# Re-timing of the mixer phases: placement of the late u projections, width and eviction pace of the output projection, weight prefetch depth

A Trainium2 kernel in Tile, reviewed for correctness before it was run.

## The reference

~~~python
import math
import jax, jax.numpy as jnp
from jax import lax
import numpy as np
D_MODEL = 2048
BATCH = 1
SEQ = 256
DEPTH = 2
DEC_BATCH = 8
DEC_SEQ = 4
PAST_LEN = 2048
PAGE_SIZE = 128
S5_WIDTH = D_MODEL // 2
CONV_WIDTH = D_MODEL - S5_WIDTH
S5_GROUP_CH = 16
S5_GROUPS = S5_WIDTH // S5_GROUP_CH
S5_STATE = 64
IN_COLS = S5_WIDTH + 2 * CONV_WIDTH
CONV_K = 31
D_FF = (11 * D_MODEL) // 4
FFN_K = 3
PE_DIM = 256
LN_EPS = 1e-5
DT_MIN = 1e-3
DT_MAX = 1e-1
ALPHA = (2.0 * DEPTH) ** 0.25
BETA = (8.0 * DEPTH) ** -0.25
kernel_name = "hymba_s5_conformer_convffn_deepnorm_step"
def _ln(x, g, b):
    xf = x.astype(jnp.float32)
    mu = xf.mean(-1, keepdims=True)
    var = jnp.square(xf - mu).mean(-1, keepdims=True)
    y = (xf - mu) * lax.rsqrt(var + LN_EPS) * g.astype(jnp.float32) + b.astype(jnp.float32)
    return y.astype(x.dtype)
def _causal_dwconv(x, buf, w, b):
    k = w.shape[0]
    c = x.shape[-1]
    xp = jnp.concatenate([buf.astype(x.dtype), x], axis=1)
    y = lax.conv_general_dilated(xp, w.astype(x.dtype)[:, None, :], window_strides=(1,), padding='VALID',
                                 dimension_numbers=('NWC', 'WIO', 'NWC'), feature_group_count=c)
    return y + b.astype(x.dtype), xp[:, xp.shape[1] - (k - 1):]
def _cplx_combine(e1, e2):
    a1r, a1i, b1r, b1i = e1
    a2r, a2i, b2r, b2i = e2
    ar = a1r * a2r - a1i * a2i
    ai = a1r * a2i + a1i * a2r
    br = a2r * b1r - a2i * b1i + b2r
    bi = a2r * b1i + a2i * b1r + b2i
    return (ar, ai, br, bi)
def _s5(u, h0_re, h0_im, lam_re, lam_im, log_dt, b_re, b_im, c_re, c_im, d):
    n, t, _ = u.shape
    f32 = jnp.float32
    uf = u.astype(f32).reshape(n, t, S5_GROUPS, S5_GROUP_CH)
    lr = lam_re.astype(f32)
    li = lam_im.astype(f32)
    dt = jnp.exp(log_dt.astype(f32))[:, None]
    mag = jnp.exp(lr * dt)
    ab_re = mag * jnp.cos(li * dt)
    ab_im = mag * jnp.sin(li * dt)
    num_re = ab_re - 1.0
    num_im = ab_im
    den = lr * lr + li * li
    q_re = (num_re * lr + num_im * li) / den
    q_im = (num_im * lr - num_re * li) / den
    br = b_re.astype(f32)
    bi = b_im.astype(f32)
    bb_re = q_re[..., None] * br - q_im[..., None] * bi
    bb_im = q_re[..., None] * bi + q_im[..., None] * br
    bu_re = jnp.einsum('ntgh,gph->ntgp', uf, bb_re)
    bu_im = jnp.einsum('ntgh,gph->ntgp', uf, bb_im)
    h0r = h0_re.astype(f32)
    h0i = h0_im.astype(f32)
    bu_re = bu_re.at[:, 0].add(ab_re * h0r - ab_im * h0i)
    bu_im = bu_im.at[:, 0].add(ab_re * h0i + ab_im * h0r)
    a_re = jnp.broadcast_to(ab_re, bu_re.shape)
    a_im = jnp.broadcast_to(ab_im, bu_im.shape)
    _, _, h_re, h_im = lax.associative_scan(_cplx_combine, (a_re, a_im, bu_re, bu_im), axis=1)
    y = (jnp.einsum('ghp,ntgp->ntgh', c_re.astype(f32), h_re)
         - jnp.einsum('ghp,ntgp->ntgh', c_im.astype(f32), h_im)
         + d.astype(f32) * uf)
    return y.reshape(n, t, S5_WIDTH), h_re[:, -1], h_im[:, -1]
def _layer(x, p, h0_re, h0_im, conv_buf, ffn_buf, lw):
    (w_in, s5_lam_re, s5_lam_im, s5_log_dt, s5_b_re, s5_b_im, s5_c_re, s5_c_im, s5_d, s5_w_glu,
     conv_w, conv_b, conv_ln_g, conv_ln_b, w_out, ln1_g, ln1_b,
     ffn_w_up, ffn_conv_w, ffn_conv_b, ffn_w_down, ln2_g, ln2_b,
     pe_w, pe_w_gate, ln3_g, ln3_b) = lw
    z = x @ w_in
    u = z[..., :S5_WIDTH]
    cv = z[..., S5_WIDTH:S5_WIDTH + CONV_WIDTH]
    cg = z[..., S5_WIDTH + CONV_WIDTH:]
    y5, h_re, h_im = _s5(u, h0_re, h0_im, s5_lam_re, s5_lam_im, s5_log_dt,
                         s5_b_re, s5_b_im, s5_c_re, s5_c_im, s5_d)
    g5 = jax.nn.gelu(y5.astype(x.dtype))
    s5_out = g5 * jax.nn.sigmoid(g5 @ s5_w_glu)
    c = cv * jax.nn.sigmoid(cg)
    c, new_conv = _causal_dwconv(c, conv_buf, conv_w, conv_b)
    c = jax.nn.silu(_ln(c, conv_ln_g, conv_ln_b))
    mix = jnp.concatenate([s5_out, c], axis=-1) @ w_out
    x = _ln(ALPHA * x + mix, ln1_g, ln1_b)
    hup = x @ ffn_w_up
    hup, new_ffn = _causal_dwconv(hup, ffn_buf, ffn_conv_w, ffn_conv_b)
    gate, val = jnp.split(hup, 2, axis=-1)
    x = _ln(ALPHA * x + (jax.nn.silu(gate) * val) @ ffn_w_down, ln2_g, ln2_b)
    e = p @ pe_w
    x = _ln(ALPHA * x + jax.nn.sigmoid(x @ pe_w_gate) * e, ln3_g, ln3_b)
    return x, h_re, h_im, new_conv, new_ffn
def setup_inputs(seed: int = 0) -> dict:
    key = jax.random.key(seed)
    ks = jax.random.split(key, 48)
    f32 = jnp.float32
    nrm = lambda k, s: jax.random.normal(k, s, f32)
    L = DEPTH
    n_idx = jnp.arange(S5_STATE, dtype=f32)
    inp = {}
    inp['x_prompt'] = nrm(ks[0], (BATCH, SEQ, D_MODEL))
    inp['x_sample'] = nrm(ks[1], (DEC_BATCH, DEC_SEQ, D_MODEL))
    inp['state_s5_re'] = 0.3 * nrm(ks[2], (L, DEC_BATCH, S5_GROUPS, S5_STATE))
    inp['state_s5_im'] = 0.3 * nrm(ks[3], (L, DEC_BATCH, S5_GROUPS, S5_STATE))
    inp['cache_conv'] = 0.5 * nrm(ks[4], (L, DEC_BATCH, CONV_K - 1, CONV_WIDTH))
    inp['cache_ffn_conv'] = nrm(ks[5], (L, DEC_BATCH, FFN_K - 1, 2 * D_FF))
    inp['p_prompt'] = nrm(ks[6], (L, BATCH, SEQ, PE_DIM))
    inp['p_sample'] = nrm(ks[7], (L, DEC_BATCH, DEC_SEQ, PE_DIM))
    inp['w_in'] = nrm(ks[8], (L, D_MODEL, IN_COLS)) * D_MODEL ** -0.5
    inp['s5_lam_re'] = -0.5 + 0.01 * nrm(ks[9], (L, S5_GROUPS, S5_STATE))
    inp['s5_lam_im'] = math.pi * n_idx + 0.01 * nrm(ks[10], (L, S5_GROUPS, S5_STATE))
    inp['s5_log_dt'] = jax.random.uniform(ks[11], (L, S5_GROUPS), f32, math.log(DT_MIN), math.log(DT_MAX))
    inp['s5_b_re'] = nrm(ks[12], (L, S5_GROUPS, S5_STATE, S5_GROUP_CH)) * (2 * S5_GROUP_CH) ** -0.5
    inp['s5_b_im'] = nrm(ks[13], (L, S5_GROUPS, S5_STATE, S5_GROUP_CH)) * (2 * S5_GROUP_CH) ** -0.5
    inp['s5_c_re'] = nrm(ks[14], (L, S5_GROUPS, S5_GROUP_CH, S5_STATE)) * (2 * S5_STATE) ** -0.5
    inp['s5_c_im'] = nrm(ks[15], (L, S5_GROUPS, S5_GROUP_CH, S5_STATE)) * (2 * S5_STATE) ** -0.5
    inp['s5_d'] = nrm(ks[16], (L, S5_GROUPS, S5_GROUP_CH))
    inp['s5_w_glu'] = nrm(ks[17], (L, S5_WIDTH, S5_WIDTH)) * S5_WIDTH ** -0.5
    inp['conv_w'] = nrm(ks[18], (L, CONV_K, CONV_WIDTH)) * CONV_K ** -0.5
    inp['conv_b'] = 0.01 * nrm(ks[19], (L, CONV_WIDTH))
    inp['conv_ln_g'] = 1.0 + 0.02 * nrm(ks[20], (L, CONV_WIDTH))
    inp['conv_ln_b'] = 0.01 * nrm(ks[21], (L, CONV_WIDTH))
    inp['w_out'] = nrm(ks[22], (L, D_MODEL, D_MODEL)) * D_MODEL ** -0.5 * BETA
    inp['ln1_g'] = 1.0 + 0.02 * nrm(ks[23], (L, D_MODEL))
    inp['ln1_b'] = 0.01 * nrm(ks[24], (L, D_MODEL))
    inp['ffn_w_up'] = nrm(ks[25], (L, D_MODEL, 2 * D_FF)) * D_MODEL ** -0.5
    inp['ffn_conv_w'] = nrm(ks[26], (L, FFN_K, 2 * D_FF)) * FFN_K ** -0.5
    inp['ffn_conv_b'] = 0.01 * nrm(ks[27], (L, 2 * D_FF))
    inp['ffn_w_down'] = nrm(ks[28], (L, D_FF, D_MODEL)) * D_FF ** -0.5 * BETA
    inp['ln2_g'] = 1.0 + 0.02 * nrm(ks[29], (L, D_MODEL))
    inp['ln2_b'] = 0.01 * nrm(ks[30], (L, D_MODEL))
    inp['pe_w'] = nrm(ks[31], (L, PE_DIM, D_MODEL)) * PE_DIM ** -0.5 * BETA
    inp['pe_w_gate'] = nrm(ks[32], (L, D_MODEL, D_MODEL)) * D_MODEL ** -0.5
    inp['ln3_g'] = 1.0 + 0.02 * nrm(ks[33], (L, D_MODEL))
    inp['ln3_b'] = 0.01 * nrm(ks[34], (L, D_MODEL))
    return inp
def reference(x_prompt, x_sample, state_s5_re, state_s5_im, cache_conv, cache_ffn_conv, p_prompt, p_sample,
              w_in, s5_lam_re, s5_lam_im, s5_log_dt, s5_b_re, s5_b_im, s5_c_re, s5_c_im, s5_d, s5_w_glu,
              conv_w, conv_b, conv_ln_g, conv_ln_b, w_out, ln1_g, ln1_b,
              ffn_w_up, ffn_conv_w, ffn_conv_b, ffn_w_down, ln2_g, ln2_b,
              pe_w, pe_w_gate, ln3_g, ln3_b):
    nb = x_prompt.shape[0]
    xp = x_prompt
    xs = x_sample
    zero_h = jnp.zeros((nb, S5_GROUPS, S5_STATE), jnp.float32)
    zero_conv = jnp.zeros((nb, CONV_K - 1, CONV_WIDTH), x_prompt.dtype)
    zero_ffn = jnp.zeros((nb, FFN_K - 1, 2 * D_FF), x_prompt.dtype)
    p_re, p_im, p_cv, p_ff = [], [], [], []
    s_re, s_im, s_cv, s_ff = [], [], [], []
    for i in range(DEPTH):
        lw = (w_in[i], s5_lam_re[i], s5_lam_im[i], s5_log_dt[i], s5_b_re[i], s5_b_im[i], s5_c_re[i], s5_c_im[i],
              s5_d[i], s5_w_glu[i], conv_w[i], conv_b[i], conv_ln_g[i], conv_ln_b[i], w_out[i], ln1_g[i], ln1_b[i],
              ffn_w_up[i], ffn_conv_w[i], ffn_conv_b[i], ffn_w_down[i], ln2_g[i], ln2_b[i],
              pe_w[i], pe_w_gate[i], ln3_g[i], ln3_b[i])
        xp, hr, hi, cvb, ffb = _layer(xp, p_prompt[i], zero_h, zero_h, zero_conv, zero_ffn, lw)
        p_re.append(hr); p_im.append(hi); p_cv.append(cvb); p_ff.append(ffb)
        xs, hr, hi, cvb, ffb = _layer(xs, p_sample[i], state_s5_re[i], state_s5_im[i],
                                      cache_conv[i], cache_ffn_conv[i], lw)
        s_re.append(hr); s_im.append(hi); s_cv.append(cvb); s_ff.append(ffb)
    return (xp, xs,
            jnp.stack(p_re), jnp.stack(p_im), jnp.stack(p_cv), jnp.stack(p_ff),
            jnp.stack(s_re), jnp.stack(s_im), jnp.stack(s_cv), jnp.stack(s_ff))
_drawn_inputs = setup_inputs
def setup_inputs(seed=0):
    import zlib
    import numpy as np
    out = dict(_drawn_inputs(seed))
    spreads = {}
    factors = {'s5_lam_re': 16.666,
     'conv_b': 8.0,
     'conv_ln_g': 8.0,
     'conv_ln_b': 37.47,
     'ln1_b': 3.839,
     'ffn_conv_b': 8.0,
     'ln2_b': 3.711,
     'ln3_b': 3.852,
     's5_c_re': 5.025,
     's5_c_im': 5.053,
     's5_w_glu': 2.711}
    for name, (base, spread) in spreads.items():
        noise = np.random.default_rng([zlib.crc32(name.encode()), seed]).standard_normal(out[name].shape)
        drawn = base * np.exp(spread * noise) if base else spread * noise
        out[name] = __import__('jax').numpy.asarray(drawn.astype(out[name].dtype))
    for name, factor in factors.items():
        out[name] = (out[name] * factor).astype(out[name].dtype)
    return out
~~~

## The kernel before

This version passed the check below.

Parts that the change does not touch are left out, as marked.

~~~python
from contextlib import ExitStack
import concourse.bass as bass
import concourse.tile as tile
from concourse import mybir
from concourse.masks import make_identity
F32 = mybir.dt.float32
F32R = mybir.dt.float32r
I32 = mybir.dt.int32
AF = mybir.ActivationFunctionType
OP = mybir.AluOpType
P = 128
DM = 2048
KD = DM // P
SEQ = 256
NB = 8
NT = 4
TOK = SEQ + NB * NT
DEPTH = 2
GROUPS = 64
ST = 64
CIN = 16
NPAIR = GROUPS // 2
S5C = 8
CVC = 8
CK = 31
FF = 44
FH = (15, 15, 14)
PEK = 2
EPS = 1e-5
ALPHA = (2.0 * DEPTH) ** 0.25
CW = 30 + SEQ + 1
CS = CK - 1 + NT + 1
CBW = CW + NB * CS
STW = CBW - 3
EW = 2 + SEQ + NB * 6
TG = TOK // 3
STEP = 4
NCH = TOK // STEP
UB = 8
SB = 8
SPLIT_AHEAD = 2
RAW_BUFS = 4
SUB_BUFS = 5
LO_BUFS = 4
RATE = (1.05, 0.9)
SETUP_RATE = 3
BANK = 1400.0
TICK = 2
U_LAG = 8000.0
BACK_LAG = 7000.0
LOAD_LAG = 8000.0
PS_LAG = 1500.0
PJ_LAG = 6000.0
Q_LAG = 3000.0
W1 = 8
MEAN = 4
B_LAG = 6000.0
M0_LAG = 8000.0
L0_LAG = 4000.0
LOOK = 1
EV_GAP = 10
NATIVE = 10
U_AT = {1: [4], 2: [5], 5: [6]}
U_END = 7
V_CUT = (6, 9)
PRM = {}
_o = 0
for _n, _w in (("ln1_g", 16), ("ln1_b", 16), ("ln2_g", 16), ("ln2_b", 16),
               ("conv_b", 8), ("conv_ln_g", 8), ("conv_ln_b", 8), ("s5_d", 8),
               ("ffn_conv_w0", 88), ("ffn_conv_w1", 88), ("ffn_conv_w2", 88), ("ffn_conv_b", 88)):
    PRM[_n] = _o
    _o += _w
NPRM = _o
NMIX = PRM["ffn_conv_w0"]
EPARTS = ((0, 1), (2, 3, 4, 5), (6, 7), (8, 9), (10, 11, 12, 13), (14, 15))
def _order(mat, ms, ks, g):
    ms, ks = list(ms), list(ks)
    out = [(mat, k, m) for k in ks for m in ms[:g]]
    for m in ms[g:]:
        out += [(mat, k, m) for k in ks]
    return out
def layer_phases():
    ph = [("u0", _order("w_in", range(4), range(KD), 4))]
    for j in range(CVC):
        ph.append((f"p{j}", _order("w_in", [8 + j, 16 + j], range(KD), 0)))
        if j in U_AT:
            ph.append((f"v{j}", _order("w_in", U_AT[j], range(KD), 0)))
    ph.append(("vz", _order("w_in", [U_END], range(KD), 0)))
    ph.append(("oc", _order("w_out", range(KD), range(8, KD), 5)))
    ph.append(("g", _order("s5_w_glu", range(8), range(8), 4)))
    ph.append(("os", _order("w_out", range(KD), range(8), 5)))
    for z, ms in enumerate(EPARTS[:3]):
        ph.append((f"e{z}", _order("pe_w", ms, range(PEK), 0)))
    j0 = 0
    for h, n in enumerate(FH):
        ms = [m for j in range(j0, j0 + n) for m in (j, FF + j)]
        ph.append((f"up{h}", _order("ffn_w_up", ms, range(KD), 5 if h == 0 else 0)))
        ks = list(range(j0, j0 + n))
        dn = [("ffn_w_down", k, m) for m in (0, 1) for k in ks[:-2]]
        dn += [("ffn_w_down", k, m) for m in (0, 1) for k in ks[-2:]]
        dn += _order("ffn_w_down", range(2, KD), ks, 0)
        ph.append((f"dn{h}", dn))
        j0 += n
    for z, ms in enumerate(EPARTS[3:]):
        ph.append((f"e{3 + z}", _order("pe_w", ms, range(PEK), 0)))
    ph.append(("pg", _order("pe_w_gate", range(KD), range(KD), 5)))
    return ph
PHASES = layer_phases()
NBLK = sum(len(b) for _, b in PHASES)
NUNIT = NBLK // UB
# ... lines 111 to 128 left out
class Core:
    def __init__(self, tc, a, ctx):
# ... lines 131 to 136 left out
        self.late, self.timed = [], []
        self.evq, self.ev_pos, self.acc_n = [], 0, 0
        self.lz, self.lz_n = None, 0
        self.pos = 0
        self.next_dma = 0
        self.next_hi = 0
# ... lines 143 to 146 left out
    def stream_dma(self, upto):
        upto = min(upto, self.nblk // UB - 1)
        while self.next_dma <= upto:
            u = self.next_dma
            t = self.wp.tile([P, UB * P], F32, tag="wraw", name="wraw", bufs=RAW_BUFS)
# ... lines 152 to 154 left out
    def stream_hi(self, upto):
        upto = min(upto, self.nblk // SB - 1)
        while self.next_hi <= upto:
            s = self.next_hi
            if s < NATIVE:
                self.stream_dma(s)
                self.sub[s] = [self.raw.pop(s)]
                self.next_hi += 1
                self.stream_dma(s + RAW_BUFS - 1)
                continue
            self.stream_dma(s + 1)
            hi = self.wp.tile([P, SB * P], F32R, tag="whi", name="whi", bufs=SUB_BUFS)
            self.nc.scalar.activation(hi, self.raw[s], AF.Copy)
            self.sub[s] = [hi]
            self.next_hi += 1
    def stream_lo(self, upto):
        upto = min(upto, self.nblk // SB - 1)
        while self.next_lo <= upto:
            s = self.next_lo
            self.stream_hi(s)
            if s < NATIVE:
                self.next_lo += 1
                continue
            lo = self.wp.tile([P, SB * P], F32R, tag="wlo", name="wlo", bufs=LO_BUFS)
            self.V.tensor_tensor(lo, self.raw.pop(s), self.sub[s][0].bitcast(F32), OP.subtract)
            self.sub[s].append(lo)
            self.next_lo += 1
            self.stream_dma(s + RAW_BUFS)
    def next_block(self):
        s, o = divmod(self.pos, SB)
        if o == 0:
            ahead = min(SPLIT_AHEAD, s)
            self.stream_hi(s + ahead + 1)
            self.stream_lo(s + ahead)
            self.sub.pop(s - 1, None)
        if o % TICK == 0:
            if s < NATIVE:
                self.need(2 * s + o // 4)
            self.tick()
        self.pos += 1
        return [w[:, o * P:(o + 1) * P] for w in self.sub[s]]
    def start(self, gen, rate):
        b = [gen, rate, 0.0]
        self.bg.append(b)
        return b
    def defer(self, n, fn):
        self.late.append([n, fn])
    def at(self, ns, fn):
        self.timed.append((self.pe_t + ns, fn))
    def run_timed(self, force=False):
        for x in list(self.timed):
            if force or x[0] <= self.pe_t:
# ... lines 207 to 211 left out
    def tick(self):
        for x in self.late:
            x[0] -= 1
        while self.late and self.late[0][0] <= 0:
            self.late.pop(0)[1]()
        self.run_timed()
        if self.scan:
            self.scan[2] = min(self.scan[2] + self.rate * (self.pe_t - self.pe_l), BANK)
            while self.scan and self.scan[2] > 0 and self.step(self.scan):
                pass
        self.pe_l = self.pe_t
        for b in list(self.bg):
            if b is self.scan:
                continue
            b[2] = min(b[2] + b[1], 2 * b[1])
            while b[2] > 0 and self.step(b):
                pass
    def step(self, b):
# ... lines 230 to 232 left out
        except StopIteration:
            if b in self.bg:
                self.bg.remove(b)
            if b is self.scan:
                self.scan = None
            return False
        if cost is None:
            return False
        b[2] -= self.dve_t - t if b is self.scan else cost
        return True
    def finish(self, b):
        while b in self.bg:
            self.step(b)
            self.run_timed(True)
    def among(self, gens):
        while gens:
# ... lines 249 to 269 left out
    def need(self, k):
        while self.lz is not None and self.lz_n <= k + LOOK:
            try:
                next(self.lz)
# ... lines 274 to 276 left out
    def acc_tile(self):
        while self.evq and self.evq[0][0] <= self.acc_n - 5:
            self.evict()
        self.acc_n += 1
        return self.ps.tile([P, 512], F32, tag="acc", name="acc", bufs=5)
    def evict(self):
        self.evq.pop(0)[1]()
        self.ev_pos = self.pos
    def sums(self, blocks):
        tot = {}
        for _, k, m in blocks:
            tot[m] = tot.get(m, 0) + 1
        return tot, {m: 0 for m in tot}, {}
    def run(self, blocks, xs, evac, sums=None, wide=False):
        nc = self.nc
        tot, seen, accs = sums or self.sums(blocks)
        k0, pend = blocks[0][1], []
        for _, k, m in blocks:
            if pend and k != k0:
                for out, w, xl in pend:
                    nc.tensor.matmul(out, w, xl, start=False, stop=False)
                pend = []
            w = self.next_block()
            if m not in accs:
                if wide and len(accs) == 4:
                    accs[m] = (1 << 30, self.ps.tile([P, 512], F32, tag="one", name="acc5", bufs=1))
# ... lines 303 to 311 left out
            else:
                xh, xl = xs(k)
                self.pe_t += 400.0
                nc.tensor.matmul(out, w[0], xh, start=first, stop=False)
                if k == k0 and not last and (pend or not seen[m]):
                    nc.tensor.matmul(out, w[1], xh, start=False, stop=False)
                    pend.append((out, w[0], xl))
                else:
                    nc.tensor.matmul(out, w[0], xl, start=False, stop=False)
                    nc.tensor.matmul(out, w[1], xh, start=False, stop=last)
            seen[m] += 1
            if last:
                a, t = accs.pop(m)
                self.evq.append((a, lambda m=m, t=t: evac(m, t[:, :TOK])))
            if self.evq and self.pos - self.ev_pos >= EV_GAP:
                self.evict()
        while self.evq:
            self.evict()
    def strips(self, out, w, x, start, stop):
        for b in range(4):
            c = slice(32 * b, 32 * b + 32)
            self.nc.tensor.matmul(out[c], w[:, c], x, start=start, stop=stop, tile_position=(0, 32 * b))
    def ln_begin(self, n):
        return {"n": n, "i": 0}
    def ln_tile(self, tag, bufs=1):
        return self.lp.tile([P, TOK], F32, tag=tag, name=tag, bufs=bufs)
    def ln_banks(self, st, n):
        if st["n"] != DM:
            return [self.acc_tile() for _ in range(n)]
        t = self.ps.tile([P, 2, 512], F32, tag="two", name="lnp", bufs=1)
        return [t[:, i] for i in range(n)]
    def ln_acc(self, st, v, last=False):
        nc = self.nc
        i = st["i"]
        st["i"] += 1
        if i == 0:
            def mean():
                cps = self.ln_banks(st, 1)[0]
                nc.tensor.matmul(cps[:, :TOK], self.ones_1, v, start=True, stop=True)
                st["c"], st["s1"], st["s2"] = self.ln_tile("ln_c"), self.ln_tile("ln_s1"), self.ln_tile("ln_s2")
                nc.scalar.activation(st["c"], cps[:, :TOK], AF.Copy, scale=1.0 / P)
# ... lines 353 to 359 left out
        def shift():
            if not (last and st.get("pre")):
                self.V.tensor_tensor(v, v, st["c"], OP.subtract)
            st["q"] = self.ln_tile("ln_q", 1)
# ... lines 364 to 372 left out
    def ln_pre(self, st, v, scale=1.0):
        def pre():
            st["pre"] = True
            self.V.scalar_tensor_tensor(v, v, scale, st["c"], op0=OP.mult, op1=OP.subtract)
        self.defer(3, pre)
    def ln_finish(self, st, fill=None, keep=False, subs=()):
        nc = self.nc
        fill = fill or (lambda i: None)
        V = self.V
        full, col = self.ones_d, self.ones_d[:, 0:1]
# ... lines 383 to 392 left out
        stats(0, 1, st["s2"])
        nc.tensor.matmul(b1[:, :TOK], full, st["s1"], start=True, stop=False)
        fill(0)
        stats(1, 0, tail[0])
        nc.tensor.matmul(b1[:, :TOK], full, tail[0], start=False, stop=True)
        stats(1, 1, tail[1])
        q, t, w = [self.lp.tile([TG, 3], F32, tag=f"ln_n{k}", name=f"ln_n{k}", bufs=1) for k in range(3)]
        e = self.lp.tile([TG, 6], F32, tag="ln_ne", name="ln_ne", bufs=1)
        yi = self.lp.tile([TG, 3], I32, tag="ln_ni", name="ln_ni", bufs=1)
        subs = list(subs)
        def sub(n=1):
            while subs and n:
                subs.pop(0)()
                n -= 1
# ... lines 407 to 434 left out
        dg = self.lp.tile([TG, 3, TG], F32, tag="ln_dg", name="ln_dg", bufs=1)
# ... lines 436 to 439 left out
        nc.tensor.matmul(b0[:, 8:8 + TOK], self.ones_1[:TG], dg.rearrange("p z t -> p (z t)"),
                         start=True, stop=True)
        if keep:
            for k, n in (("md", "ln_s1"), ("r", "ln_s2")):
# ... lines 444 to 453 left out
    def split_hi(self, k, src, scale=1.0):
        self.nc.scalar.activation(self.xh[k], src, AF.Copy, scale=scale)
    def split_lo(self, k, src, scale=1.0):
        if scale == 1.0:
            self.V.tensor_tensor(self.xl[k], src, self.xh[k].bitcast(F32), OP.subtract)
        else:
            self.V.scalar_tensor_tensor(self.xl[k], src, scale, self.xh[k].bitcast(F32),
                                                op0=OP.mult, op1=OP.subtract)
    def split_x(self, k, src, scale=1.0):
        self.split_hi(k, src, scale)
        self.split_lo(k, src, scale)
    def xs(self, k):
        self.need(k)
        return self.xh[k], self.xl[k]
    def prm(self, name, i):
        if name in ("ln3_g", "ln3_b"):
# ... lines 470 to 474 left out
    def ln_layer(self, st, which, fill=None):
        nc = self.nc
        early = 2 if which == 3 else 2
        self.ln_finish(st, fill, subs=[lambda m=m: self.ln_sub(st, self.x32[m]) for m in range(early)])
        gb = [(self.prm(f"ln{which}_g", m), self.prm(f"ln{which}_b", m)) for m in range(KD)]
        def norm(m):
            t = self.ln_scale(st, self.x32[m])
            g, b = gb[m]
            nc.scalar.activation(self.xh[m], t, AF.Identity, bias=b, scale=g)
            nc.scalar.activation(self.x32[m], t, AF.Identity, bias=b, scale=g)
        def low(m):
            self.V.tensor_tensor(self.xl[m], self.x32[m], self.xh[m].bitcast(F32), OP.subtract)
        self.lazy(self.pipeline(KD, ((2, norm), (3, low), (0, lambda m: m < early or self.ln_sub(st, self.x32[m])))))
        self.need(-LOOK)
        if fill:
            fill(2)
    def setup(self, mp):
        nc, a = self.nc, self.a
        C = DEPTH * NPAIR
        V = self.V
# ... lines 495 to 508 left out
        MG = 12582912.0
# ... lines 510 to 529 left out
        thr = mp.tile([P, C], F32R, tag="yw", name="thr", bufs=1)
# ... lines 531 to 602 left out
        tp = self.ps.tile([P, 512], F32, tag="one", name="tp", bufs=1)
# ... lines 604 to 625 left out
    def stack_tile(self, mp):
        return mp.tile([P, 4, STW], F32, tag="stack", name="stack", bufs=1)
    def s5(self, l, mp):
        nc, a = self.nc, self.a
        V, G = self.V, nc.gpsimd
        N4 = 4 * NCH
        def once(n, shp):
            return mp.tile(shp, F32, name=n, tag=n, bufs=1)
# ... lines 634 to 641 left out
        H = once("hin", [P, 2, 4, NCH])
# ... lines 643 to 649 left out
        def work(shp):
# ... lines 651 to 655 left out
            t = mp.tile([P, 2 * N4], F32, tag="sw", name="sw", bufs=4)[:, :n]
# ... lines 657 to 659 left out
        def initial():
            hw = mp.tile([P, NPAIR, NB], F32, name="hw", tag="yw")
# ... lines 662 to 671 left out
        def load_b(c, eng):
            bt = mp.tile([P, 4, 2, ST], F32, name="sbt", tag="sbt", bufs=1)
            eng.dma_start(bt, a["s5b"][l, c])
            return bt
        def load_e(c, eng, bt=None):
            bt = bt or load_b(c, eng)
            qb = mp.tile([P, 4, 2, ST], F32, name="sqb", tag="sqb", bufs=1)
# ... lines 679 to 683 left out
        def load_o(c, eng):
            cc = mp.tile([P, 4, 2, CIN], F32, name="scc", tag="scc", bufs=1)
            eng.dma_start(cc, a["s5c"][l][:, 4 * c:4 * c + 4])
            bc = mp.tile([P, 4, 2, CIN], F32, name="sbc", tag="sbc", bufs=1)
            eng.dma_start(bc, a["s5bs"][l][:, 4 * c:4 * c + 4])
            return cc, bc
        def load_u(c):
            us = mp.tile([P, 4, NCH], F32, name="ust", tag="ust", bufs=2)
# ... lines 692 to 708 left out
        def make_o(c, cc, bc):
# ... lines 710 to 739 left out
            kps = self.ps.tile([P, 512], F32, tag="one", name="kps", bufs=1)
# ... lines 741 to 753 left out
            kd = self.dp.tile([P, 7 * 2 * CIN], F32, tag="k_d", name="k_d", bufs=2)
# ... lines 755 to 763 left out
            def back():
                for s in range(4):
                    nc.sync.dma_start(tm[32 * s:32 * s + 32], kw[:, :, (3 - s) * 32:(3 - s) * 32 + P])
                self.at(LOAD_LAG, lambda: state.update(o=c))
            self.at(BACK_LAG, back)
        def tables(c):
            tb = mp.tile([P, 2, N4], I32, tag="stb", name="stb", bufs=1)
# ... lines 771 to 780 left out
            f = tb.bitcast(F32)
            self.at(2500.0, lambda: nc.scalar.activation(f, tb, AF.Sin, scale=6.283185307179586 / 4294967296.0))
            return f
        def inject(us):
            v = self.ps.tile([P, 2, 512], F32, tag="two", name="bu", bufs=1)
            self.pe_t += 1000.0
            for q in range(4):
                for i in range(2):
                    self.strips(v[:, i, q * NCH:(q + 1) * NCH], em[:, q, i], us[:, q], True, True)
            return v
        def scan(c, v, tb):
            shp = [P, 2, N4]
            cosb, sinb = [tb[:, k:k + 1].to_broadcast(shp) for k in range(2)]
            A, B = work(shp), work(shp)
# ... lines 795 to 816 left out
            def final():
# ... lines 818 to 820 left out
                for i in range(2):
                    G.tensor_tensor(f[:, :, i, 1:], f[:, :, i, 1:], Bv[:, i, :, e:], OP.add)
            finals.append(final)
        def project(c, us):
            y = self.ps.tile([P, 512], F32, tag="one", name="y", bufs=1)
            self.pe_t += 1500.0
            for q in range(4):
                o = y[:, q * NCH:(q + 1) * NCH]
                self.strips(o, tm[:, q], us[:, q], True, False)
                self.strips(o, om[:, q, 0], H[:, 0, q], False, False)
                self.strips(o, om[:, q, 1], H[:, 1, q], False, True)
            return y
        def gelu(c, y):
            y5 = mp.tile([P, N4], F32, tag="y5", name="y5", bufs=1)
            w = mp.tile([P, N4], F32, tag="yw", name="yw", bufs=1)
            nc.scalar.activation(w, y[:, :N4], AF.Square)
            nc.scalar.activation(y5, y[:, :N4], AF.Copy)
            self.at(PS_LAG + 1000.0, lambda: state.update(y=False))
            nc.scalar.activation(w, w, AF.Identity, bias=1.0, scale=0.044715)
            yield from self.wait(1500.0)
# ... lines 841 to 844 left out
            d = self.dp.tile([P, 4, NCH], F32, tag="y_d", name="y_d", bufs=2)
# ... lines 846 to 848 left out
            def back():
                for q in range(4):
                    nc.sync.dma_start(u[32 * q:32 * q + 32], dv[:, :, q])
                self.gdone.append((c, self.pe_t + LOAD_LAG))
            self.at(BACK_LAG, back)
        state = {"i": -1, "p": -1, "e": -1, "o": -1, "y": False, "k": False}
        finals = []
        def prep():
            if l == 0:
                yield from self.wait(Q_LAG)
            while l and not self.u_d:
                yield None
            ge = load_e(0, nc.gpsimd, bt0)
            yield from self.wait(L0_LAG if l == 0 else LOAD_LAG)
            go = go0
            for c in range(S5C):
# ... lines 865 to 868 left out
                if c + 1 < S5C:
                    self.at(B_LAG, lambda: nxt.append(load_e(c + 1, nc.sync)))
                yield from make_o(c, *go)
                if c + 1 < S5C:
# ... lines 873 to 895 left out
        def loads():
            for c in range(S5C):
# ... lines 898 to 900 left out
                us[c] = load_u(c)
                self.at(LOAD_LAG, lambda c=c: ready.add(c))
        def tail(c, us):
            yield from self.wait(PJ_LAG)
            while finals:
                finals.pop(0)()
            while state["o"] < c or state["k"]:
                yield None
            state["y"] = True
            y = project(c, us)
            state["p"] = c
# ... lines 912 to 925 left out
    def mixer(self, l, ph):
        nc, a = self.nc, self.a
        V = self.V
        with self.tc.tile_pool(name="mx", bufs=1) as mp:
            self.u32 = [mp.tile([P, TOK], F32, name=f"u32_{c}", tag=f"u32_{c}") for c in range(S5C)]
            cvo = [mp.tile([P, TOK], F32, name=f"cvo_{c}", tag=f"cvo_{c}") for c in range(CVC)]
            self.u_d, self.gdone = {}, []
            scan = self.scan = self.start(self.s5(l, mp), 0.0)
            def ev_u(m, acc):
                t = self.u32[m].rearrange("p (s n) -> p s n", s=STEP)
                nc.scalar.activation(t, acc.rearrange("p (n s) -> p s n", s=STEP), AF.Copy)
                d = self.dp.tile([P, STEP, NCH], F32, tag=f"u_d{m}", name=f"u_d{m}", bufs=1)
                nc.gpsimd.dma_start(d, t)
                self.u_d[m] = (d, self.pe_t + U_LAG)
            self.run(ph["u0"], self.xs, ev_u)
            cst = self.ln_begin(CVC * P)
            stacks, cbuf = {}, {}
            def stack(j):
                cb, d = cbuf.pop(j)
                cw = mp.tile([P, 4, 8, 32], F32, tag="cw", name="cw", bufs=1)
# ... lines 946 to 956 left out
            gsplit = set()
            def split_g(force=False, n=S5C):
                while n and self.gdone and (force or self.gdone[0][1] <= self.pe_t):
                    c = self.gdone.pop(0)[0]
                    self.split_x(c, self.u32[c])
                    gsplit.add(c)
                    n -= 1
            def conv(j):
                st, cw = stacks.pop(j)
                o = self.acc_tile()
                for k in range(8):
                    self.tick()
                    self.pe_t += 500.0
                    for b in range(4):
                        nc.tensor.matmul(o[32 * b:32 * b + 32, :SEQ], cw[:, b, k], st[:, b, 4 * k:4 * k + SEQ],
                                         start=(k == 0), stop=False, tile_position=(0, 32 * b))
                    for b in range(4):
                        nc.tensor.matmul(o[32 * b:32 * b + 32, SEQ:TOK], cw[:, b, k], window(st, b, CW + 4 * k),
                                         start=False, stop=(k == 7), tile_position=(0, 32 * b))
                nc.scalar.activation(cvo[j], o[:, :TOK], AF.Identity, bias=self.prm("conv_b", j))
                self.ln_acc(cst, cvo[j], j == CVC - 1)
            for j in range(CVC):
                cb = mp.tile([P, CBW], F32, tag="cbuf", name="cbuf", bufs=1)
                nc.gpsimd.dma_start(cb, a["convi"][l, j])
                d = self.dp.tile([P, CBW], F32, tag="cb_d", name="cb_d", bufs=2)
                cbuf[j] = (cb, d)
                part = {}
                def ev(m, acc):
                    t = mp.tile([P, TOK], F32, tag="cvt", name="cvt", bufs=3)
# ... lines 986 to 991 left out
                    def glu():
# ... lines 993 to 998 left out
                        nc.gpsimd.dma_start(d, cb)
                        part["done"] = True
                    self.defer(2, glu)
                self.run(ph[f"p{j}"], self.xs, ev)
                if j:
                    conv(j - 1)
                while "done" not in part:
                    self.late.pop(0)[1]()
                stack(j)
                if j in U_AT:
                    self.run(ph[f"v{j}"], self.xs, ev_u)
            vz = ph["vz"]
            vsum = self.sums(vz)
            self.run(vz[:V_CUT[0]], self.xs, ev_u, vsum)
            conv(CVC - 1)
            self.run(vz[V_CUT[0]:V_CUT[1]], self.xs, ev_u, vsum)
            self.flush()
            self.ln_finish(cst, lambda z: z and self.run(vz[V_CUT[1]:], self.xs, ev_u, vsum), keep=True)
            th = {}
            def c_norm(j):
                t = self.ln_scale(cst, cvo[j])
                nc.scalar.activation(cvo[j], t, AF.Identity, bias=self.prm("conv_ln_b", j),
                                     scale=self.prm("conv_ln_g", j))
                nc.scalar.activation(t, cvo[j], AF.Tanh, scale=0.5)
                th[j] = t
            def c_silu(j):
                V.scalar_tensor_tensor(cvo[j], th.pop(j), 1.0, cvo[j], op0=OP.add, op1=OP.mult)
                self.split_hi(8 + j, cvo[j], 0.5)
            self.lazy(self.pipeline(CVC, ((0, lambda j: self.ln_sub(cst, cvo[j])), (1, c_norm), (2, c_silu),
                                          (3, lambda j: self.split_lo(8 + j, cvo[j], 0.5)))))
            def xs_c(k):
                self.need(k - 8)
                return self.xh[k], self.xl[k]
            def ev_c(m, acc):
                V.scalar_tensor_tensor(self.x32[m], self.x32[m], ALPHA, acc, op0=OP.mult, op1=OP.add)
            self.run(ph["oc"], xs_c, ev_c, wide=True)
            def xs_g(k):
                split_g()
                while k not in gsplit:
                    self.step(scan)
                    self.run_timed(True)
                    split_g(True)
                return self.xh[k], self.xl[k]
            def ev_g(m, acc):
                t = mp.tile([P, TOK], F32, tag="cvt", name="gt", bufs=3)
                nc.scalar.activation(t, acc, AF.Tanh, scale=0.25)
                w = mp.tile([P, TOK], F32, tag="cvt", name="gt", bufs=3)
                V.scalar_tensor_tensor(w.rearrange("p (n s) -> p s n", s=STEP),
                                       t.rearrange("p (s n) -> p s n", s=STEP), 1.0,
                                       self.u32[m].rearrange("p (s n) -> p s n", s=STEP), op0=OP.add, op1=OP.mult)
                self.split_x(8 + m, w, 0.25)
            self.run(ph["g"], xs_g, ev_g)
            self.finish(scan)
            self.load_p(l, mp)
            st = self.ln_begin(DM)
            def ev_s(m, acc):
                V.tensor_tensor(self.x32[m], self.x32[m], acc, OP.add)
                self.ln_acc(st, self.x32[m], m == KD - 1)
                if m == 6:
                    self.ln_pre(st, self.x32[KD - 1])
            self.run(ph["os"], lambda k: (self.xh[8 + k], self.xl[8 + k]), ev_s, wide=True)
        return st
    def load_p(self, l, mp):
        nc = self.nc
        self.phi = self.pp.tile([P, PEK, TOK], F32R, name="phi", tag="phi", bufs=1)
        self.plo = self.pp.tile([P, PEK, TOK], F32R, name="plo", tag="plo", bufs=1)
        p32 = mp.tile([P, PEK, TOK], F32, name="p32", tag="sw", bufs=4)
        nc.sync.dma_start(p32, self.a["pt"][l])
        nc.scalar.activation(self.phi, p32, AF.Copy)
        self.V.tensor_tensor(self.plo, p32, self.phi.bitcast(F32), OP.subtract)
    def embed_part(self, ph, z, e):
        self.run(ph[f"e{z}"], lambda k: (self.phi[:, k], self.plo[:, k]),
                 lambda m, acc: self.nc.scalar.activation(e[m % 8], acc, AF.Copy, scale=0.5))
    def ffn(self, l, ph, st, e8):
        nc, a = self.nc, self.a
        V = self.V
        with self.tc.tile_pool(name="ff", bufs=1) as fp:
            self.parf = fp.tile([P, NPRM - NMIX], F32, name="parf", tag="parf")
            nc.sync.dma_start(self.parf, a["prm"][l][:, NMIX:])
            NH = 2 * max(FH)
            ring = [fp.tile([P, EW], F32, name=f"fe{i}", tag=f"fe{i}") for i in range(3)]
# ... lines 1080 to 1082 left out
            hh = [fp.tile([P, TOK], F32R, name=f"hh{i}", tag=f"hh{i}") for i in range(nh)]
            hl = [fp.tile([P, TOK], F32R, name=f"hl{i}", tag=f"hl{i}") for i in range(nh)]
# ... lines 1085 to 1088 left out
            def ev_up(m, acc):
# ... lines 1090 to 1097 left out
                o = fp.tile([P, EW], F32, tag="fo", name="fo", bufs=3)
# ... lines 1099 to 1111 left out
                th = fp.tile([P, EW], F32, tag="fth", name="fth", bufs=3)
# ... lines 1113 to 1120 left out
                V.scalar_tensor_tensor(hl[i], h, 0.5, hh[i].bitcast(F32), op0=OP.mult, op1=OP.subtract)
            self.ln_layer(st, 1, lambda z: self.embed_part(ph, z, e8))
            st = self.ln_begin(DM)
            def ev_d0(m, acc):
                V.scalar_tensor_tensor(self.x32[m], self.x32[m], ALPHA, acc, op0=OP.mult, op1=OP.add)
            def ev_dn(m, acc):
                V.tensor_tensor(self.x32[m], self.x32[m], acc, OP.add)
                if last:
                    self.ln_acc(st, self.x32[m], m == KD - 1)
                    if m == 6:
                        self.ln_pre(st, self.x32[KD - 1])
            j0 = 0
            for h, n in enumerate(FH):
                last = h == len(FH) - 1
                cache = fp.tile([P, NH, NB, 2], F32, name="fcache", tag="fcache")
                nc.sync.dma_start(cache[:, :2 * n], a["ffni"][l][:, j0:j0 + n].rearrange("p j g b t -> p (j g) b t"))
                stage = fp.tile([P, NH, 9, 2], F32, name="fstage", tag="fstage")
                self.run(ph[f"up{h}"], self.xs, ev_up, wide=True)
                nc.gpsimd.dma_start(a["ffno"][l][:, j0:j0 + n].rearrange("p j g b t -> p (j g) b t"), stage[:, :2 * n])
                self.run(ph[f"dn{h}"], lambda k: (hh[k - j0], hl[k - j0]), ev_d0 if h == 0 else ev_dn)
                j0 += n
        return st
# ... lines 1143 to 1145 left out
    def embed(self, l, ph, st, e8):
        nc, a = self.nc, self.a
        V = self.V
        with self.tc.tile_pool(name="pg", bufs=1) as ep:
            e = e8 + [ep.tile([P, TOK], F32, name=f"e{m}", tag=f"e{m}") for m in range(8, KD)]
            self.ln_layer(st, 2, lambda z: self.embed_part(ph, 3 + z, e[8:]))
            st3 = self.ln_begin(DM)
            st3["mean"] = 4
            def ev(m, acc):
                t = ep.tile([P, TOK], F32, tag="et", name="et", bufs=2)
                nc.scalar.activation(t, acc, AF.Tanh, scale=0.5)
                V.scalar_tensor_tensor(t, t, 1.0, e[m], op0=OP.add, op1=OP.mult)
                V.scalar_tensor_tensor(self.x32[m], self.x32[m], 1.0 if m == KD - 1 else ALPHA, t,
                                       op0=OP.mult, op1=OP.add)
                self.ln_acc(st3, self.x32[m], m == KD - 1)
                if m == 6:
                    self.ln_pre(st3, self.x32[KD - 1], ALPHA)
            self.run(ph["pg"], self.xs, ev, wide=True)
        if l + 1 < DEPTH:
            self.ln_layer(st3, 3)
            return
        early = 0
        self.ln_finish(st3, subs=[lambda m=m: self.ln_sub(st3, self.x32[m]) for m in range(early)])
        def out(m):
            t = self.ln_scale(st3, self.x32[m])
            nc.scalar.activation(self.x32[m], t, AF.Identity, bias=self.prm("ln3_b", m), scale=self.prm("ln3_g", m))
            nc.sync.dma_start(a["y"][m], self.x32[m])
        for _ in self.pipeline(KD, ((0, lambda m: m < early or self.ln_sub(st3, self.x32[m])), (1, out))):
            pass
    def build(self):
        nc, tc, a = self.nc, self.tc, self.a
        ctx = self.ctx
        self.pp = ctx.enter_context(tc.tile_pool(name="pp", bufs=1))
        self.wp = ctx.enter_context(tc.tile_pool(name="wp", bufs=1))
        self.lp = ctx.enter_context(tc.tile_pool(name="lp", bufs=1))
        self.ps = ctx.enter_context(tc.tile_pool(name="ps", bufs=1, space=bass.MemoryType.PSUM))
        self.dp = ctx.enter_context(tc.tile_pool(name="dp", bufs=1, space=bass.MemoryType.DRAM))
        pp = self.pp
        self.x32 = [pp.tile([P, TOK], F32, name=f"x32_{k}") for k in range(KD)]
        self.xh = [pp.tile([P, TOK], F32R, name=f"xh_{k}") for k in range(KD)]
        self.xl = [pp.tile([P, TOK], F32R, name=f"xl_{k}") for k in range(KD)]
        self.ones_d = pp.tile([P, P], F32, name="ones_d")
        self.ones_1 = pp.tile([P, P], F32, name="ones_1")
        self.ident = pp.tile([P, P], F32, name="ident")
        self.quart = pp.tile([P, 1], I32, name="quart")
        self.tix = pp.tile([P, NCH], I32, name="tix")
        self.keep = pp.tile([P, NCH], F32, name="keep")
        self.eye = pp.tile([P, 32], F32, name="eye")
        for k in range(KD):
            nc.sync.dma_start(self.x32[k], a["xt"][k])
            if k % 2 and k < 2 * RAW_BUFS:
                self.stream_dma(k // 2)
        nc.vector.memset(self.ones_d, 1.0 / DM)
        nc.vector.memset(self.ones_1, 1.0)
        warm = self.lp.tile([P, 1], F32, tag="warm", name="warm", bufs=1)
# ... lines 1201 to 1209 left out
        for k in (64, 96):
            nc.gpsimd.tensor_tensor(self.eye, self.eye, self.ident[:, k:k + 32], OP.add)
        self.lazy(self.pipeline(KD, ((0, lambda k: self.split_hi(k, self.x32[k])),
                                     (1, lambda k: self.split_lo(k, self.x32[k])))))
        self.ln3 = pp.tile([P, DEPTH, 2, KD], F32, name="ln3")
        nc.sync.dma_start(self.ln3, a["ln3"])
        self.mask2 = pp.tile([P, 2], F32, name="mask2")
        nc.sync.dma_start(self.mask2, a["mask2"])
        C = DEPTH * NPAIR
        self.mag = pp.tile([P, C], F32, name="mag")
        self.aP = pp.tile([P, 2, 4, C], F32, name="aP")
        self.q = pp.tile([P, 2, C], F32, name="q")
        self.fint = pp.tile([P, C], I32, name="fint")
        self.qd = self.dp.tile([C, STEP, 2, P], F32, name="q_d")
        ph = dict(PHASES)
        for l in range(DEPTH):
            self.layer = l
            self.par = pp.tile([P, NMIX], F32, name="par", tag="par", bufs=1)
            nc.sync.dma_start(self.par, a["prm"][l][:, :NMIX])
            st = self.mixer(l, ph)
            with tc.tile_pool(name="e8", bufs=1) as ep:
                e8 = [ep.tile([P, TOK], F32, name=f"e{m}", tag=f"e{m}") for m in range(8)]
                st = self.ffn(l, ph, st, e8)
                self.embed(l, ph, st, e8)
        assert self.pos == self.nblk
def hybrid_kernel(tc, a):
    with tc.manual_schedule(), ExitStack() as ctx:
        Core(tc, a, ctx).build()
def _pack(inp):
# ... lines 1239 to 1251 left out
    o["wts"] = wts.reshape(DEPTH * NUNIT, P, UB * P)
    def feat(xp, xs):
        x = np.concatenate([xp.reshape(SEQ, -1), xs.reshape(NB * NT, -1)], 0)
        return np.ascontiguousarray(x.T)
    o["xt"] = feat(f["x_prompt"], f["x_sample"]).reshape(KD, P, TOK)
    o["pt"] = np.stack([feat(f["p_prompt"][l], f["p_sample"][l]).reshape(PEK, P, TOK).transpose(1, 0, 2)
                        for l in range(DEPTH)])
# ... lines 1259 to 1268 left out
    o["prm"] = prm
    o["ln3"] = np.stack([f[n].reshape(DEPTH, KD, P) for n in ("ln3_g", "ln3_b")], 1).transpose(3, 0, 1, 2)
    def st(v):
        return v.reshape(DEPTH, NPAIR, 2, ST).transpose(2, 3, 0, 1).reshape(P, DEPTH * NPAIR)
# ... lines 1273 to 1302 left out
OUTS = {
    "y": (KD, P, TOK),
    "fin": (DEPTH, P, NPAIR, 2, 9),
    "convo": (DEPTH, CVC, P, CBW),
# ... lines 1307 to 1322 left out
def kernel(**inputs):
# ... lines 1324 to 1328 left out
    for name, v in packed.items():
        arrays[f"in_{name}_dram"] = v
        a[name] = nc.dram_tensor(f"in_{name}_dram", v.shape, F32, kind="ExternalInput").ap()
    for i, (name, shape) in enumerate(OUTS.items()):
        a[name] = nc.dram_tensor(f"out_{i}_dram", shape, F32, kind="ExternalOutput").ap()
# ... lines 1334 to 1338 left out
~~~

## The change

The change re-orders the mixer's matmul work so that the tensor engine has better cover at its thin spots. The `w_in` columns for u tiles 4 and 6 move to other conv trips, and the last u tile is cut so that most of it fills the conv layer norm. The conv half of `w_out` runs four accumulators wide instead of five, which leaves the `one` PSUM bank to the S5 scan. Both `w_out` halves evict every 6 blocks, and the raw-weight DMA is requested one tile later, so that it need not wait for a slot that was only just released.

~~~diff
--- before.py
+++ after.py
@@ -58,12 +58,13 @@
 M0_LAG = 8000.0
 L0_LAG = 4000.0
 LOOK = 1
 EV_GAP = 10
+HALF_GAP = 6
 NATIVE = 10
-U_AT = {1: [4], 2: [5], 5: [6]}
+U_AT = {0: [4], 2: [5], 7: [6]}
 U_END = 7
-V_CUT = (6, 9)
+V_CUT = (0, 4)
 PRM = {}
 _o = 0
 for _n, _w in (("ln1_g", 16), ("ln1_b", 16), ("ln2_g", 16), ("ln2_b", 16),
                ("conv_b", 8), ("conv_ln_g", 8), ("conv_ln_b", 8), ("s5_d", 8),
@@ -85,9 +86,9 @@
         ph.append((f"p{j}", _order("w_in", [8 + j, 16 + j], range(KD), 0)))
         if j in U_AT:
             ph.append((f"v{j}", _order("w_in", U_AT[j], range(KD), 0)))
     ph.append(("vz", _order("w_in", [U_END], range(KD), 0)))
-    ph.append(("oc", _order("w_out", range(KD), range(8, KD), 5)))
+    ph.append(("oc", _order("w_out", range(KD), range(8, KD), 4)))
     ph.append(("g", _order("s5_w_glu", range(8), range(8), 4)))
     ph.append(("os", _order("w_out", range(KD), range(8), 5)))
     for z, ms in enumerate(EPARTS[:3]):
         ph.append((f"e{z}", _order("pe_w", ms, range(PEK), 0)))
@@ -178,9 +179,9 @@
             lo = self.wp.tile([P, SB * P], F32R, tag="wlo", name="wlo", bufs=LO_BUFS)
             self.V.tensor_tensor(lo, self.raw.pop(s), self.sub[s][0].bitcast(F32), OP.subtract)
             self.sub[s].append(lo)
             self.next_lo += 1
-            self.stream_dma(s + RAW_BUFS)
+            self.stream_dma(s + RAW_BUFS - 1)
     def next_block(self):
         s, o = divmod(self.pos, SB)
         if o == 0:
             ahead = min(SPLIT_AHEAD, s)
@@ -286,9 +287,9 @@
         tot = {}
         for _, k, m in blocks:
             tot[m] = tot.get(m, 0) + 1
         return tot, {m: 0 for m in tot}, {}
-    def run(self, blocks, xs, evac, sums=None, wide=False):
+    def run(self, blocks, xs, evac, sums=None, wide=False, gap=EV_GAP):
         nc = self.nc
         tot, seen, accs = sums or self.sums(blocks)
         k0, pend = blocks[0][1], []
         for _, k, m in blocks:
@@ -322,9 +323,9 @@
             seen[m] += 1
             if last:
                 a, t = accs.pop(m)
                 self.evq.append((a, lambda m=m, t=t: evac(m, t[:, :TOK])))
-            if self.evq and self.pos - self.ev_pos >= EV_GAP:
+            if self.evq and self.pos - self.ev_pos >= gap:
                 self.evict()
         while self.evq:
             self.evict()
     def strips(self, out, w, x, start, stop):
@@ -1008,9 +1009,8 @@
                 if j in U_AT:
                     self.run(ph[f"v{j}"], self.xs, ev_u)
             vz = ph["vz"]
             vsum = self.sums(vz)
-            self.run(vz[:V_CUT[0]], self.xs, ev_u, vsum)
             conv(CVC - 1)
             self.run(vz[V_CUT[0]:V_CUT[1]], self.xs, ev_u, vsum)
             self.flush()
             self.ln_finish(cst, lambda z: z and self.run(vz[V_CUT[1]:], self.xs, ev_u, vsum), keep=True)
@@ -1030,9 +1030,9 @@
                 self.need(k - 8)
                 return self.xh[k], self.xl[k]
             def ev_c(m, acc):
                 V.scalar_tensor_tensor(self.x32[m], self.x32[m], ALPHA, acc, op0=OP.mult, op1=OP.add)
-            self.run(ph["oc"], xs_c, ev_c, wide=True)
+            self.run(ph["oc"], xs_c, ev_c, gap=HALF_GAP)
             def xs_g(k):
                 split_g()
                 while k not in gsplit:
                     self.step(scan)
@@ -1055,9 +1055,9 @@
                 V.tensor_tensor(self.x32[m], self.x32[m], acc, OP.add)
                 self.ln_acc(st, self.x32[m], m == KD - 1)
                 if m == 6:
                     self.ln_pre(st, self.x32[KD - 1])
-            self.run(ph["os"], lambda k: (self.xh[8 + k], self.xl[8 + k]), ev_s, wide=True)
+            self.run(ph["os"], lambda k: (self.xh[8 + k], self.xl[8 + k]), ev_s, wide=True, gap=HALF_GAP)
         return st
     def load_p(self, l, mp):
         nc = self.nc
         self.phi = self.pp.tile([P, PEK, TOK], F32R, name="phi", tag="phi", bufs=1)
~~~

## The check

The check is the build for the chip, then a run in the instruction-level simulator with its race detector on. The run must end, and the outputs must be finite and agree with the reference within bounds. The ways it can end:

A. it passes
B. a data race: two accesses to the same memory (SBUF, PSUM or DRAM) that nothing orders, a PSUM bank conflict among them
C. a semaphore race: a wait that different increments can meet, or an increment or clear that is not ordered with a wait and can change what the wait sees
D. deadlock or hang: instructions wait on each other for ever, whether the build finds the cycle, the simulator stops, or the run times out
E. NaN or inf turns up in an output or on the way
F. wrong values: finite, but they differ from the reference by more than the check allows
G. a read of memory that was never written or still holds another tile's data, or an access out of bounds
H. the build refuses the kernel: no space, an operand or instruction that the hardware rules do not allow, or a check of the builder such as low-precision accumulation
I. the chip stops the program with an error

## The review, before the run

**PSUM slots (deadlock), the highest risk.** The tags are `acc` with 5 banks, `one` with 1 and `two` with 2, which makes all eight banks.

- `oc` now groups 4 columns and is not `wide`, so its open sums are four `acc` tiles. Column 4 makes five live tiles. Column 5 opens at block 41, and the gap of 6 in `run` has evicted column 0 by then. No slot is needed before its reader has been emitted.
- `oc` runs while the scan still allocates `kps` and `y` from `one`. Dropping `wide` there removes a contender for that bank.
- `os` stays `wide`, but follows `self.finish(scan)`, so `one` is free.
- The `1 << 30` key at the head of `evq` can hold back forced evictions, so `os` needs counting. Its first five sums end at blocks 36 to 40. With gap 6, evictions fall at 36, 42, 48, 54 and 60, and the `one` tile leaves at 60. Columns 5 to 8 open at 41, 49, 57 and 65. At block 57 the live `acc` tiles are columns 5, 6 and 7. Five are never exceeded, and pressure is lower than with gap 10.

**Split `vz`.** With `V_CUT = (0, 4)`, `conv(7)` takes and reads its `acc` tile first. Four blocks then open the u7 sum, `ln_finish` takes two `acc` tiles, and `vz[4:]` closes the sum with 12 blocks. That is three live tiles.

The deferred `pend` matmul of block 0 is emitted when k becomes 1, inside the first segment, so it is not lost at the cut. In the second segment `seen[m]` is 4 and `pend` is empty, so the plain branch runs. `tot` is shared through `vsum`, so start and stop fall once each. Per the Trainium skill's PSUM page, a starting matmul clears flags over its whole bank, on the quadrants its output touches. The open sum has its own bank, so the norm's starts cannot touch it.

**Weight order.** `PHASES` is built from the same `U_AT` and `_order` that `run` walks. Columns 4, 5, 6 and 7 each appear once, and the block count is unchanged. `v0`, `v2` and `v7` are requested by name under `if j in U_AT`.

**Raw stream.** After the low part of s, tiles s+1 to s+3 are held instead of s+1 to s+4, in 4 buffers. `stream_hi` calls `self.stream_dma(s + 1)` before it reads `self.raw[s]`, so no lookup can miss. At the native boundary, s=8 now requests tile 13 rather than 14, and hi(12) then asks for 13, which exists. This waits less than before. `whi` keeps 5 buffers, and a pending matmul reaches at most 5 blocks back.

**Scan with later u6.** Missing inputs make the generator yield `None`. `xs_g` and `finish` force the timed callbacks. u7 is produced before `oc`, whose 128 blocks advance `pe_t` by about 51 µs, well past `U_LAG`. `split_g` is called only from `xs_g`, so xh[0..7] are not overwritten while `vz` still reads them.

**Conv staging.** `stack(j)` still follows `conv(j-1)`, so the single `stack` and `cw` buffers keep their order. `v7` lies between `stack(7)` and `conv(7)`. With no `v1`, the deferred work of `conv(0)` simply runs in `p2`.

**Deferred layer norm.** `late` is drained from its head, so mean, shift and `pre` keep their order at any gap. The old pace drained about five columns together at the end of `os`, so closer evictions are not new. `ln_pre` there has scale 1.0, so it commutes with adding the accumulator.

**Races, memory, numerics.** There is no new tile, shape or dtype. Every wait that the data needs comes from tracked tile accesses. Each sum keeps its k order and the arithmetic is the same apart from where low-part products fall.

The least trusted place is the scan's hidden waits, now that c=6 can start later and more of it may run in forced mode.

Chances: A 87%, B 2%, C 1%, D 5%, E 1%, F 2%, G 1%, H 1%, I 0%.

Forecast: A.

## The result

The version passed the check. It also gave the right result on a Trainium2 chip.

## An earlier try

An earlier version of this change deadlocked:

~~~text
DeadlockException: Deadlock detected!
Tile kps_3898 (needed by I-3899, InstMatmult from kernel.py::745) is waiting for a slot of tag 'one' of pool 'ps' (bufs=1); all of that tag's slots are held by acc5_3606.
Tile wraw_4048 (needed by I-4049, InstDMACopy from kernel.py::153) is waiting for a slot of tag 'wraw' (without tag= or offset=, a tile's tag is its name) of pool 'wp' (bufs=4); all of that tag's slots are held by wraw_3779, wraw_3820, wraw_3895, wraw_3955.
If the tiles on a line above must be live at the same time, raise bufs= for their tag or give some of them another tag.
  line 1334, in kernel: with tile.TileContext(nc) as tc:
~~~

From that version to this one:

~~~diff
--- before.py
+++ after.py
@@ -81,19 +81,19 @@
         out += [(mat, k, m) for k in ks]
     return out
 def layer_phases():
     ph = [("u0", _order("w_in", range(4), range(KD), 4))]
     for j in range(CVC):
         ph.append((f"p{j}", _order("w_in", [8 + j, 16 + j], range(KD), 0)))
         if j in U_AT:
             ph.append((f"v{j}", _order("w_in", U_AT[j], range(KD), 0)))
     ph.append(("vz", _order("w_in", [U_END], range(KD), 0)))
-    ph.append(("oc", _order("w_out", range(KD), range(8, KD), 5)))
+    ph.append(("oc", _order("w_out", range(KD), range(8, KD), 4)))
     ph.append(("g", _order("s5_w_glu", range(8), range(8), 4)))
     ph.append(("os", _order("w_out", range(KD), range(8), 5)))
     for z, ms in enumerate(EPARTS[:3]):
         ph.append((f"e{z}", _order("pe_w", ms, range(PEK), 0)))
     j0 = 0
     for h, n in enumerate(FH):
         ms = [m for j in range(j0, j0 + n) for m in (j, FF + j)]
         ph.append((f"up{h}", _order("ffn_w_up", ms, range(KD), 5 if h == 0 else 0)))
         ks = list(range(j0, j0 + n))
@@ -1025,19 +1025,19 @@
                 V.scalar_tensor_tensor(cvo[j], th.pop(j), 1.0, cvo[j], op0=OP.add, op1=OP.mult)
                 self.split_hi(8 + j, cvo[j], 0.5)
             self.lazy(self.pipeline(CVC, ((0, lambda j: self.ln_sub(cst, cvo[j])), (1, c_norm), (2, c_silu),
                                           (3, lambda j: self.split_lo(8 + j, cvo[j], 0.5)))))
             def xs_c(k):
                 self.need(k - 8)
                 return self.xh[k], self.xl[k]
             def ev_c(m, acc):
                 V.scalar_tensor_tensor(self.x32[m], self.x32[m], ALPHA, acc, op0=OP.mult, op1=OP.add)
-            self.run(ph["oc"], xs_c, ev_c, wide=True, gap=HALF_GAP)
+            self.run(ph["oc"], xs_c, ev_c, gap=HALF_GAP)
             def xs_g(k):
                 split_g()
                 while k not in gsplit:
                     self.step(scan)
                     self.run_timed(True)
                     split_g(True)
                 return self.xh[k], self.xl[k]
             def ev_g(m, acc):
                 t = mp.tile([P, TOK], F32, tag="cvt", name="gt", bufs=3)
~~~

## Which parts matter

Each of these was run through the same check:

- the change without its part at lines 89 to 89 (from `ph.append(("oc", _order("w_out", range(KD), range(8, KD), 5)))`) of the kernel before: passed the check

## Why

**The `one` bank decides.** PSUM tag `one` has `bufs=1`, and three takers matter here: `kps` in `make_o`, `y` in `project`, and `acc5`, the fifth open sum of a `wide` run.

In the earlier try, `acc5_3606` carries the lower number and comes first in code order; `kps_3898` comes later. `kps_3898`, needed by the matmul I-3899, then waits for the slot that `acc5_3606` holds.

Had oc kept `wide=True` with groups of five, `acc5` would open at block 5. With gap 6 its turn to be evicted comes at block 60: five sums, at 36, 42, 48, 54 and 60. Its key `1 << 30` exempts it from the forced eviction in `acc_tile`. A scan step that asks for `kps` in between writes its matmul ahead of what frees `acc5`. The missing edge of the cycle is then either `acc5`'s remaining matmuls, behind I-3899 on the tensor engine, or its eviction, held up by later work. The message does not say which.

The final version differs from that try in two parts: group 4 instead of 5, and oc's `run` without `wide=True`. The run with group 5 restored but `wide` still dropped passed. So dropping `wide` is enough. By the code, group 4 alone would also keep `acc5` away, since all four sums are popped before column 4 opens and `len(accs) == 4` is never met; not run.

**Prefetch depth.** The try's diff leaves `self.stream_dma(s + RAW_BUFS - 1)` alone, so the try had it too. The message's `wraw_4048` line is therefore most likely a result of the stall. No lookup can miss, because `stream_hi` calls `self.stream_dma(s + 1)` before it uses `self.raw[s]`.

**`acc` slots.** With group 4, sums finish at blocks 29 to 32 and column 0 leaves at 29, before column 4 opens at 33. With group 5 and no `wide`, column 0 leaves at 36 and column 5 opens at 41, which makes exactly five live tiles. That variant passed.

**`os` stays wide.** It is safe because `self.finish(scan)` comes before it, so no `kps` or `y` is left to write. The `g` run already steps the scan until all eight columns are in `gsplit`, so by the code every `kps` and `y` is emitted before `os` even apart from that call.

**The split u7 sum.** `vz[0:4]` covers k=0 to 3. The product held back in `pend` at k=0 is issued when k becomes 1, inside the first piece. A first piece of one block would end with `pend` unissued, because after the loop only `evq` is drained. A low-part product would then be missing; not run. `vsum` carries `tot`, `seen` and `accs` over the cut, so the sum starts and stops once.

**Weight order.** `layer_phases` and `mixer` both read `U_AT`. The stream stays in step because both walk the conv trips in the same order, and columns 4 to 7 each appear once. An order changed in only one of the two would pair blocks with the wrong weights.

**Not settled.** The earlier kernel ran oc wide with gap 10 and passed, though by the same count `acc5` lived until block 76. Most likely something else in the change moved a `kps` into that window, or to a harmful place within it. The later u6 tile and the new `vz` cut are candidates, and no run separates them. No run shown isolates the gap, the prefetch depth or the new `U_AT`, and none gives a time.

## On a chip

Little is open on correctness here, because the result states that this version also gave the right values on a Trainium2 chip. A simulator pass alone would leave the real timing open: `U_LAG`, `LOAD_LAG` and the 400 ns per block are the code's own estimates, and nothing shown tells whether the new order is faster.

## The review in hindsight

The forecast was right. The step that decided it was seeing that `oc` runs while the scan still allocates from `one`, and that "Dropping `wide` there removes a contender for that bank." The earlier deadlock names exactly that pair, `kps` and `acc5`. Checking that `os` follows `self.finish(scan)` closed the mixer's other wide run. The place it trusted least, the scan with a later c=6, lies close to the fault of the earlier try.

One count is off, without harm. The review says "Column 4 makes five live tiles". The gap rule evicts column 0 at block 29 already, since `ev_pos` was last set at the end of `vz`, and column 4 opens at block 33. The review's number is an upper bound, so its conclusion stands.

It also did not work out how long `acc5` would have lived in `oc` with `wide` kept, though its own count for `os` gives the same blocks. Blocks 5 to 60 of 128 would have shown how heavily the verdict rests on that one argument.

## What to carry to other kernels

When work is moved in time, list every taker of each tag with `bufs=1` and check whether a background generator can write one of them between the first write and the release of another. A borrowed slot that was safe under the old placement may not be safe under the new one: the wide run passed before and deadlocked after the move. Where a deadlock message has several lines, compare with a passing version that shares the suspected part: the prefetch depth was the same in both, so that depth alone was not the fault.
